# A change to a kernel

A Trainium2 kernel in Tile. Each change is traced through the code before it is run; then its result is given, and at the end why.

## The inputs

From the reference program:

~~~python
D_MODEL = 1024
BATCH = 1
SEQ = 512
DEPTH = 2
N_MIXERS = 2
HEAD_DIM = 64
A_Q_HEADS = 12
A_KV_HEADS = 4
A_GROUP = A_Q_HEADS // A_KV_HEADS
WINDOW = 128
BLOCK = 128
SPAN = BLOCK + 2 * WINDOW
B_HEADS = 12
GRID_W = 64
NB_ROWS_MAX = 8
NB_COLS = 16
MEM_HEADS = 4
MEM_LEN = 256
N_BUCKETS = 32
MAX_DISTANCE = 128
D_FF = -(-8 * D_MODEL // (3 * 256)) * 256
RMS_EPS = 1e-6
A_IN = (A_Q_HEADS + 2 * A_KV_HEADS + MEM_HEADS) * HEAD_DIM
B_IN = (3 * B_HEADS + MEM_HEADS) * HEAD_DIM
MIX_WIDTH = (A_Q_HEADS + MEM_HEADS) * HEAD_DIM
NEG = -1e30
DEPTH_2 = 1
CHUNK = 64
RWKV_HEAD_DIM = 64
RWKV_WIDTH = D_MODEL
RWKV_HEADS = RWKV_WIDTH // RWKV_HEAD_DIM
CONV_WIDTH = D_MODEL
CONV_KERNEL = 31
DECAY_LORA = D_MODEL // 16
A_LORA = D_MODEL // 16
V_LORA = D_MODEL // 32
G_LORA = D_MODEL // 8
D_FF_2 = -(-8 * D_MODEL // (3 * 256)) * 256
N_IN_COLS = 3 * RWKV_WIDTH + 2 * CONV_WIDTH + 2 * D_MODEL
LN_EPS = 1e-5
GN_EPS = 64e-5
_drawn_inputs = setup_inputs
def setup_inputs(seed=0):
    out = dict(first_inputs(seed))
    for name, value in second_inputs(seed + 1).items():
        if name != "x":
            out[name + "_2"] = value
    return out
def setup_inputs(seed=0):
    import zlib
    import numpy as np
    out = dict(_drawn_inputs(seed))
    spreads = {}
    factors = {'sink_a': 8.0,
     'post_ffn_norm_2': 3.04,
     'decay_w1_2': 3.373,
     'decay_w2_2': 3.676,
     'gn_w_2': 4.063,
     'gn_b_2': 48.262,
     'conv_b_2': 8.0,
     'conv_ln_b_2': 36.916,
     'conv_ln_w_2': 5.798}
    for name, (base, spread) in spreads.items():
        noise = np.random.default_rng([zlib.crc32(name.encode()), seed]).standard_normal(out[name].shape)
        drawn = base * np.exp(spread * noise) if base else spread * noise
        out[name] = __import__('jax').numpy.asarray(drawn.astype(out[name].dtype))
    for name, factor in factors.items():
        out[name] = (out[name] * factor).astype(out[name].dtype)
    return out
~~~

## The kernel

This version passes the check below. Parts that the changes do not touch are left out, as marked.

~~~python
import math
from contextlib import ExitStack
import numpy as np
import concourse.bass as bass
import concourse.tile as tile
from concourse import mybir
from concourse.masks import make_identity
from concourse._compat import with_exitstack
F32 = mybir.dt.float32
F32R = mybir.dt.float32r
BF16 = mybir.dt.bfloat16
AF = mybir.ActivationFunctionType
ALU = mybir.AluOpType
AX = mybir.AxisListType
PSUM = bass.MemoryType.PSUM
DRAM = bass.MemoryType.DRAM
P = 128
T = 512
D = 1024
KD = D // P
NB = T // P
FF = 2816
KF = FF // P
HD = 64
NEG = -1e30
EPS = 1e-6
# ... lines 27 to 57 left out
def _constants():
    oh, mask = _t5_onehot()
    i = np.arange(P)
    blk = (i[:, None] // 64 == i[None, :] // 64).astype(np.float32)
    t = np.arange(64)
    tri = np.concatenate([i[:, None] % 64 < t[None, :], i[:, None] % 64 <= t[None, :]], 1).astype(np.float32)
    return {"c_t5_oh": oh, "c_t5_mask": mask, "c_nb_mask": _nb_masks(), "c_blk": blk, "c_tri": tri}
# ... lines 65 to 67 left out
def tile_two_blocks(ctx: ExitStack, tc: tile.TileContext, A, out, stop=99):
    nc = tc.nc
    const = ctx.enter_context(tc.tile_pool(name="const", bufs=1))
    dram = ctx.enter_context(tc.tile_pool(name="dram", bufs=1, space=DRAM))
    big = ctx.enter_context(tc.tile_pool(name="big", bufs=1))
    st = ctx.enter_context(tc.tile_pool(name="st", bufs=4))
    psp = ctx.enter_context(tc.tile_pool(name="psp", bufs=1, space=PSUM))
    ident = const.tile([P, P], F32, name="ident")
    make_identity(nc, ident)
    neg_half = const.tile([P, 1], F32, name="neg_half")
    nc.gpsimd.memset(neg_half, -0.5)
    xs = dram.tile([T, D], F32, name="xs")
    xs2 = dram.tile([T, D], F32, name="xs2")
    nbd = dram.tile([3, P, 12, 256], F32, name="nbd")
    hT_h = big.tile([P, KD, T], F32R, name="hT_h")
    hT_l = big.tile([P, KD, T], F32R, name="hT_l")
    S = Ctx()
    PS_BUFS = {"ps": 5, "po": 2, "pd": 1}
    def pst(tag="ps"):
        return psp.tile([P, T], F32, tag=tag, name=tag, bufs=PS_BUFS[tag])
    W = {}
    def weight_pools(es, raw, split_):
        W.update(raw=es.enter_context(tc.tile_pool(name="wr", bufs=raw)),
                 h=es.enter_context(tc.tile_pool(name="wh", bufs=split_)),
                 l=es.enter_context(tc.tile_pool(name="wl", bufs=split_)))
    def norm_pools(es):
        S.gp = es.enter_context(tc.tile_pool(name="gp", bufs=2))
        S.xp = es.enter_context(tc.tile_pool(name="xp", bufs=2))
    def wload(src, a, b, views=None):
        raw = W["raw"].tile([P, a, b], F32, tag="raw", name="raw")
        nc.sync.dma_start(raw, src)
        h = W["h"].tile([P, a, b], F32R, tag="wh", name="wh")
        l = W["l"].tile([P, a, b], F32R, tag="wl", name="wl")
        for to, fr in views or ((lambda t: t, lambda t: t),):
            nc.scalar.activation(to(h), fr(raw), AF.Copy)
            nc.vector.tensor_tensor(to(l), fr(raw), to(h).bitcast(F32), ALU.subtract)
        return h, l
    def wcols(w, k0, nk, c0, nc_):
        return w[k0 * P : (k0 + nk) * P, c0 : c0 + nc_].rearrange("(k p) c -> p k c", p=P)
    def mm3(ps, lh, ll, rh, rl, start, stop):
        nc.tensor.matmul(ps, lhsT=lh, rhs=rh, start=start, stop=False)
        nc.tensor.matmul(ps, lhsT=lh, rhs=rl, start=False, stop=False)
        nc.tensor.matmul(ps, lhsT=ll, rhs=rh, start=False, stop=stop)
    def split(h, l, src, view=None):
        nc.scalar.activation(h, src, AF.Copy)
        nc.vector.tensor_tensor(l, src, h.bitcast(F32), ALU.subtract)
    def gload(g):
        t = S.gp.tile([P, D], F32, tag="g", name="g")
        nc.scalar.dma_start(t, g[None, :].to_broadcast([P, D]))
        return t
    def rstd_of(src):
        junk = S.xp.tile([P, D], BF16, tag="junk", name="junk", bufs=1)
        ss = st.tile([P, 2], F32, tag="ss", name="ss")
        for i, a in enumerate(src):
            nc.scalar.activation(junk[:, i * T : i * T + a.shape[-1]], a, AF.Square, scale=1.0 / math.sqrt(D),
                                 accum_out=ss[:, i : i + 1])
        r = st.tile([P, 1], F32, tag="rstd", name="rstd")
        if len(src) == 2:
            nc.gpsimd.tensor_scalar(r, ss[:, 0:1], ss[:, 1:2], EPS, ALU.add, ALU.add)
        else:
            nc.gpsimd.tensor_scalar(r, ss[:, 0:1], EPS, None, ALU.add)
        nc.gpsimd.tensor_tensor(r, r, neg_half, ALU.pow)
        return r
    def norm_T(xt, g, dst, defer=False):
        r = rstd_of([xt])
        hn = S.xp.tile([P, D], F32, tag="hn", name="hn", bufs=HN_BUFS)
        for j in range(2):
            js = slice(j * T, (j + 1) * T)
            nc.vector.scalar_tensor_tensor(hn[:, js], xt[:, js], r, g[:, js], ALU.mult, ALU.mult)
        def rest():
            for j in range(2):
                ps = pst()
                for k in range(4):
                    nc.tensor.transpose(ps[:, k * P : (k + 1) * P], hn[:, j * T + k * P : j * T + (k + 1) * P], ident)
                for h, l, f in dst(j):
                    split(h, l, f(ps))
        return rest if defer else rest()
    HN_BUFS = 1
    def dst_plain(tb, H=None):
        h, l = H or (hT_h, hT_l)
        def f(j):
            sl = (slice(None), slice(4 * j, 4 * j + 4), slice(tb * P, tb * P + P))
            return [(h[sl], l[sl], lambda a: a.rearrange("p (k t) -> p k t", k=4))]
        return f
    def dst_unperm(b):
        def f(j):
            def v(t):
                return t[:, 4 * j : 4 * j + 4, :].rearrange("p k (r w) -> p k r w", w=64)[:, :, :, 16 * b : 16 * b + 16]
            return [(v(hT_h), v(hT_l), lambda a: a.rearrange("p (k r c) -> p k r c", k=4, r=8))]
        return f
    def dst_keytiles(tb):
        def f(j):
            res = []
            for r in range(2):
                def full(t, r=r):
                    return t[:, 4 * j : 4 * j + 4, :384].rearrange(
                        "p k (t r c) -> p k t r c", t=3, c=16)[:, :, :, 2 * tb + r, :]
                def edge(t, r=r):
                    return t[:, 4 * j : 4 * j + 4, 384:].rearrange(
                        "p k (t r c) -> p k t r c", t=2, c=8)[:, :, :, 2 * tb + r, :]
                def row(a, r=r):
                    return a.rearrange("p (k r w) -> p k r w", k=4, r=2)[:, :, r, :]
                res.append((full(hT_h), full(hT_l),
                            lambda a, row=row: row(a)[:, :, 8:56].rearrange("p k (t c) -> p k t c", c=16)))
                res.append((edge(hT_h), edge(hT_l),
                            lambda a, row=row: row(a).rearrange("p k (g c) -> p k g c", c=8)[:, :, ::7, :]))
            return res
        return f
    def rows_plain(t, tb):
        return t[tb * P : (tb + 1) * P, :]
    def rows_perm(t, b):
        return t.rearrange("(r w) d -> r w d", w=64)[:, 16 * b : 16 * b + 16, :]
    def residual(ps, tb, g_post, g_next, src, rows_in, rows_out, dst, dest=None):
        xt = S.xp.tile([P, D], F32, tag="xt", name="xt")
        nc.sync.dma_start(xt, rows_in(src, tb))
        r = rstd_of(ps)
        tmp = S.xp.tile([P, D], F32, tag="hn", name="tmp", bufs=HN_BUFS)
        for j in range(2):
            js = slice(j * T, (j + 1) * T)
            nc.vector.tensor_tensor(tmp[:, js], ps[j], g_post[:, js], ALU.mult)
        nc.vector.scalar_tensor_tensor(xt, tmp, r, xt, ALU.mult, ALU.add)
        nc.scalar.dma_start(rows_out(xs if dest is None else dest, tb), xt)
        if dst is None:
            return lambda: None
        return norm_T(xt, g_next, dst(tb), defer=True)
    TAIL = 4
    def proj_units(ws, early=False):
        ps = [pst() for _ in ws]
        for c in (slice(0, 384), slice(384, T)) if early else (slice(0, T),):
            for o, (h, l) in zip(ps, ws):
                for k in range(KD):
                    mm3(o[:, c], h[:, k, :], l[:, k, :], hT_h[:, k, c], hT_l[:, k, c], k == 0, k == KD - 1)
        return ps
    def ffn(wg, wu, wd, finish, early=True, mid=None):
        with ExitStack() as es:
            ffp = es.enter_context(tc.tile_pool(name="ff", bufs=1))
            fT = ffp.tile([P, KF, T], F32, name="fT")
            for f in range(KF):
                gh, gl = wload(wcols(wg, 0, KD, f * P, P), KD, P)
                uh, ul = wload(wcols(wu, 0, KD, f * P, P), KD, P)
                ps = proj_units([(gh, gl), (uh, ul)], f == 0 and early)
                sg = ffp.tile([P, T], F32, tag="sg", name="sg", bufs=2)
                nc.scalar.activation(sg, ps[0], AF.Silu)
                nc.vector.tensor_tensor(fT[:, f, :], sg, ps[1], ALU.mult)
            if mid is not None:
                mid()
            fsp = es.enter_context(tc.tile_pool(name="fs", bufs=TAIL + 1))
            def stat(k):
                fh = fsp.tile([P, T], F32R, tag="fh", name="fh")
                fl = fsp.tile([P, T], F32R, tag="fl", name="fl")
                split(fh, fl, fT[:, k, :])
                return fh, fl
            rows_proj(KF, wd, stat, finish, TAIL)
    def rows_proj(nk, w, stat, finish, tail_n):
        tags = ["ps"] * 5 + ["po"] * 2 + ["pd"]
        acc = [[pst(tags[2 * tb + n]) for n in range(2)] for tb in range(NB)]
        def step(k, tb, fh, fl, wh, wl):
            for n in range(2):
                mm3(acc[tb][n],
                    fh[:, tb * P : (tb + 1) * P], fl[:, tb * P : (tb + 1) * P],
                    wh[:, 0, n * T : (n + 1) * T], wl[:, 0, n * T : (n + 1) * T],
                    k == 0, k == nk - 1)
        tail = []
        for k in range(nk):
            a = (*stat(k), *wload(wcols(w, k, 1, 0, D), 1, D))
            if k < nk - tail_n:
                for tb in range(NB):
                    step(k, tb, *a)
            else:
                tail.append((k, a))
        pend = None
        for tb in range(NB):
# ... lines 240 to 245 left out
    def mem_kv(i, g):
        S.memk = mkv.tile([P, 2, 256], F32, tag="memk", name="memk")
        S.memv = mkv.tile([P, 2, 256], F32, tag="memv", name="memv")
        with tc.tile_pool(name="mk", bufs=1) as mp:
            mT_h = mp.tile([P, KD, 256], F32R, name="mT_h")
            mT_l = mp.tile([P, KD, 256], F32R, name="mT_l")
            for mb in range(2):
                xt = S.xp.tile([P, D], F32, tag="xt", name="xt")
                nc.sync.dma_start(xt, A["mem"][0, mb * P : (mb + 1) * P, :])
                norm_T(xt, g, dst_plain(mb, (mT_h, mT_l)))
            w = A["w_mem_kv"][i]
            ps = pst()
            for f in range(2):
                h, l = wload(wcols(w, 0, KD, f * P, P), KD, P)
                for k in range(KD):
                    mm3(ps[:, f * 256 : f * 256 + 256], h[:, k, :], l[:, k, :],
                        mT_h[:, k, :], mT_l[:, k, :], k == 0, k == KD - 1)
            nc.scalar.activation(S.memk, ps.rearrange("p (f c) -> p f c", f=2), AF.Copy)
            ps = [pst(), pst()]
            for q in range(2):
                h, l = wload(wcols(w, 4 * q, 4, 256, 256), 4, 256)
                for kk in range(4):
                    k = 4 * q + kk
                    for mb in range(2):
                        mm3(ps[mb][:, :256],
                            mT_h[:, k, mb * P : (mb + 1) * P], mT_l[:, k, mb * P : (mb + 1) * P],
                            h[:, kk, :], l[:, kk, :], k == 0, k == KD - 1)
            for mb in range(2):
                nc.scalar.activation(S.memv[:, mb], ps[mb][:, :256], AF.Copy)
    def col_alt(o, s, lhsT, rhs, start, stop):
        nc.tensor.matmul(o[64 * s : 64 * s + 64], lhsT=lhsT, rhs=rhs, start=start, stop=stop,
                         tile_position=(0, 64 * s))
    def mem_attention(i, qmT, b, ap):
        nm = st.tile([P, 2, 2], F32, tag="nm", name="nm")
        sm = st.tile([P, 2, 2], F32, tag="sm", name="sm")
        pr = ap.tile([P, 2, 2, 256], F32, tag="prm", name="prm", bufs=1)
        for s in range(2):
            ps = pst()
            for hp in range(2):
                nc.tensor.matmul(ps[:, hp * 256 : hp * 256 + 256],
                                 lhsT=qmT[64 * s : 64 * s + 64, hp, b * P : (b + 1) * P],
                                 rhs=S.memk[64 * s : 64 * s + 64, hp, :], start=True, stop=True)
            nc.vector.tensor_reduce(nm[:, s], ps.rearrange("p (s k) -> p s k", s=2), AX.X, ALU.max, negate=True)
            for hp in range(2):
                nc.scalar.activation(pr[:, s, hp, :], ps[:, hp * 256 : hp * 256 + 256], AF.Exp,
                                     bias=nm[:, s, hp : hp + 1], accum_out=sm[:, s, hp : hp + 1])
        nc.vector.reciprocal(sm, sm)
        for s in range(2):
            for hp in range(2):
                nc.vector.tensor_scalar(pr[:, s, hp, :], pr[:, s, hp, :], sm[:, s, hp : hp + 1], None, ALU.mult)
        yield
        pso = pst("pd")
        for hp in range(2):
            pt_ps = pst()
            for s in range(2):
                for j in range(2):
                    nc.tensor.transpose(pt_ps[:, (2 * j + s) * P : (2 * j + s + 1) * P],
                                        pr[:, s, hp, j * P : (j + 1) * P], ident)
            pt = ap.tile([P, 4, P], F32, tag="ptm", name="ptm", bufs=1)
            nc.scalar.activation(pt, pt_ps.rearrange("p (a b) -> p a b", a=4), AF.Copy)
            for j in range(2):
                for s in range(2):
                    col_alt(pso[:, hp * P : (hp + 1) * P], s, S.memv[:, j, (2 * hp + s) * HD : (2 * hp + s + 1) * HD],
                            pt[:, 2 * j + s, :], j == 0, j == 1)
        ts_ = slice(b * P, (b + 1) * P)
        split(hT_h[:, 6:8, ts_], hT_l[:, 6:8, ts_], pso[:, :256].rearrange("p (k t) -> p k t", k=2))
    def attention(b, grp, ap, nk, score, bias, init, values, wide, extra=None):
        nkt = nk // P
        pr = ap.tile([P, 6, nk], F32, tag="pr", name="pr", bufs=2)
        nm = st.tile([P, 6], F32, tag="nm6", name="nm6")
        sm = st.tile([P, 6], F32, tag="sm6", name="sm6")
# ... lines 317 to 325 left out
        if extra is not None:
            den = st.tile([P, 6], F32, tag="den", name="den")
# ... lines 328 to 336 left out
        for kt in range(nkt):
            for s in range(2):
# ... lines 339 to 341 left out
                pt = ap.tile([P, 384], F32, tag="pt", name="pt", bufs=PT_BUFS)
# ... lines 343 to 356 left out
        ts_ = slice(b * P, (b + 1) * P)
        split(hT_h[:, 3 * grp : 3 * grp + 3, ts_], hT_l[:, 3 * grp : 3 * grp + 3, ts_],
              pso[:, :384].rearrange("p (k t) -> p k t", k=3))
    def pipeline(units):
        prev = pend = None
        for u, after in [*units, (None, None)]:
            if u is not None:
                next(u)
            if prev is not None:
                next(prev[0], None)
                if pend is not None:
                    pend()
                    pend = None
                if prev[1] is not None:
                    pend = prev[1]()
            prev = (u, after) if u is not None else None
        pend()
    PT_BUFS = 4
    def out_proj(w_res, tb, finish):
        ps = [pst("po"), pst("po")]
        for k in range(KD):
            wh, wl = w_res[k]
            for n in range(2):
                mm3(ps[n],
                    hT_h[:, k, tb * P : (tb + 1) * P], hT_l[:, k, tb * P : (tb + 1) * P],
                    wh[:, 0, n * T : (n + 1) * T], wl[:, 0, n * T : (n + 1) * T], k == 0, k == KD - 1)
        return finish(ps, tb)
    def proj_T(w, cols, evac):
        for i, c0 in enumerate(cols):
            evac(i, proj_units([wload(wcols(w, 0, KD, c0, P), KD, P)])[0])
    def emit_dbg(t_src):
        nc.sync.dma_start(out, t_src)
    def neighbourhood_bias():
        WP = 497
        nbs = dram.tile([16, 12, WP], F32, name="nbs")
        with tc.tile_pool(name="nb", bufs=1) as np_:
            R = np_.tile([12, 481], F32, name="R")
            nc.gpsimd.memset(R, 0.0)
            nc.scalar.dma_start(R[:, 8:473], A["rpb_b"][0].rearrange("h a b -> h (a b)"))
            nc.scalar.dma_start(bass.AP(nbs.tensor, nbs.offset, [[WP, 12], [12 * WP + 1, 16], [1, 481]]),
                                R[:, None, :].to_broadcast([12, 16, 481]))
            mask = np_.tile([P, 3, 2, 16], F32, name="mask")
            nc.scalar.dma_start(mask, A["c_nb_mask"])
            for h0 in range(0, 12, 4):
                raw = np_.tile([P, 4, 264], F32, tag="nraw", name="nraw")
                for r in range(8):
                    src = bass.AP(nbs.tensor, nbs.offset + h0 * WP + 15 + (7 - r) * 31,
                                  [[12 * WP, 16], [WP, 4], [1, 249]])
                    nc.scalar.dma_start(raw[16 * r : 16 * r + 16, :, :249], src)
                for j in range(3):
                    var = np_.tile([P, 4, 2, P], F32, tag="nvar", name="nvar")
                    for t in range(2):
                        e = {(0, 0): 0, (2, 1): 1}.get((j, t))
                        if e is None:
                            o, n, sl, ms = 16 * t, 16, slice(0, P), mask[:, j, t, :]
                        else:
                            o, n, sl, ms = 8 + 8 * e, 8, slice(64 * e, 64 * e + 64), mask[:, j, t, 8 * e : 8 * e + 8]
                            nc.gpsimd.memset(var[:, :, t, 64 - 64 * e : 128 - 64 * e], NEG)
                        nc.gpsimd.tensor_tensor(
                            var[:, :, t, sl].rearrange("p h (r c) -> p h r c", c=n),
                            raw[:, :, o : o + 248].rearrange("p h (r c) -> p h r c", c=31)[:, :, :, :n],
                            ms[:, None, None, :].to_broadcast([P, 4, 8, n]), ALU.add)
                    nc.scalar.dma_start(nbd[j][:, h0 : h0 + 4, :], var.rearrange("p h t k -> p h (t k)"))
    with ExitStack() as es:
        norm_pools(es)
        weight_pools(es, 2, 8)
        mkv = es.enter_context(tc.tile_pool(name="mkv", bufs=1))
        g = gload(A["norm_mix_pre"][0])
        for tb in range(NB):
            xt = S.xp.tile([P, D], F32, tag="xt", name="xt")
            nc.sync.dma_start(xt, A["x"][0, tb * P : (tb + 1) * P, :])
            norm_T(xt, g, dst_plain(tb))
        t5d = dram.tile([32, 12, 512], F32, name="t5d")
        with tc.tile_pool(name="t5", bufs=1) as tp:
            oh = tp.tile([32, 512], F32, name="oh")
            nc.scalar.dma_start(oh, A["c_t5_oh"])
            tab = tp.tile([32, 12], F32, name="tab")
            nc.scalar.dma_start(tab, A["t5_table"])
            msk = tp.tile([12, 512], F32, name="msk")
            nc.scalar.dma_start(msk, A["c_t5_mask"])
            ps = pst()
            nc.tensor.matmul(ps[:12, :], lhsT=tab, rhs=oh, start=True, stop=True)
            f = tp.tile([12, 512], F32, name="f")
            nc.vector.tensor_tensor(f, ps[:12, :], msk, ALU.add)
            dst = bass.AP(t5d.tensor, t5d.offset, [[512, 12], [12 * 512 + 1, 31], [1, 511]])
            nc.scalar.dma_start(dst, f[:, None, :511].to_broadcast([12, 31, 511]))
            dst = bass.AP(t5d.tensor, t5d.offset + 31 * (12 * 512 + 1), [[512, 12], [1, 480]])
            nc.scalar.dma_start(dst, f[:, :480])
        mem_kv(0, gload(A["norm_mem"][0]))
        with tc.tile_pool(name="a0", bufs=1) as ap:
            qT = ap.tile([P, 6, T], F32, name="qT")
            kT = ap.tile([P, 2, T], F32, name="kT")
            qmT = ap.tile([P, 2, T], F32, name="qmT")
            v = ap.tile([P, NB, 256], F32, name="v")
            bias = ap.tile([P, 12, 384], F32, name="bias")
            sink = ap.tile([P, 12], F32, name="sink")
            nsink = ap.tile([P, 12], F32, name="nsink")
# ... lines 454 to 456 left out
                src = bass.AP(t5d.tensor, t5d.offset + 127 - 32 * a, [[12 * 512, 32], [512, 12], [1, 384]])
                nc.scalar.dma_start(bias[32 * a : 32 * a + 32], src)
            w = A["w_in_a"][0]
            def q_view(s):
                return (lambda t: t.rearrange("p k (g s d) -> p k g s d", g=3, s=2)[:, :, :, s],
                        lambda t: t.rearrange("p k (s g d) -> p k g s d", g=3, s=2)[:, :, :, s])
            q_views = (q_view(0), q_view(1))
            for kp in range(2):
                pss = [pst() for _ in range(3)]
                for q in range(4):
                    h, l = wload(wcols(w, 2 * q, 2, 384 * kp, 384), 2, 384, views=q_views)
                    for kk in range(2):
                        k = 2 * q + kk
                        for g_ in range(3):
                            cs = slice(g_ * P, (g_ + 1) * P)
                            mm3(pss[g_], h[:, kk, cs], l[:, kk, cs],
                                hT_h[:, k, :], hT_l[:, k, :], k == 0, k == KD - 1)
                for g_ in range(3):
                    nc.scalar.activation(qT[:, 3 * kp + g_, :], pss[g_], AF.Copy, scale=0.125)
            proj_T(w, [768, 896], lambda i, o: nc.scalar.activation(kT[:, i, :], o, AF.Copy))
            pss = [pst() for _ in range(NB)]
            for q in range(2):
                h, l = wload(wcols(w, 4 * q, 4, 1024, 256), 4, 256)
                for kk in range(4):
                    k = 4 * q + kk
                    for tb in range(NB):
                        mm3(pss[tb][:, :256],
                            hT_h[:, k, tb * P : (tb + 1) * P], hT_l[:, k, tb * P : (tb + 1) * P],
                            h[:, kk, :], l[:, kk, :], k == 0, k == KD - 1)
            for tb in range(NB):
                nc.scalar.activation(v[:, tb, :], pss[tb][:, :256], AF.Copy)
            proj_T(w, [1280, 1408], lambda i, o: nc.scalar.activation(qmT[:, i, :], o, AF.Copy, scale=0.125))
            g_post = gload(A["norm_mix_post"][0])
            g_ffn = gload(A["norm_ffn_pre"][0])
            def wout0(k):
                if k >= 6:
                    return wload(wcols(A["w_out"][0], k, 1, 0, D), 1, D)
                kp, g_ = k // 3, k % 3
                src = A["w_out"][0][384 * kp : 384 * kp + 384, :].rearrange("(s g d) c -> g s d c", s=2, g=3)[g_]
                return wload(src, 1, D)
            w_res = [wout0(k) for k in range(KD)]
            def fin(ps, tb):
                return residual(ps, tb, g_post, g_ffn, A["x"][0], rows_plain, rows_plain, dst_plain)
            def head(kp, g_, s):
                return (2 * kp + s) * 3 + g_
            def unit(i, kp):
                lo_, hi_ = max(0, i - 1), min(NB - 1, i + 1)
                nk = (hi_ - lo_ + 1) * P
                off = (lo_ - (i - 1)) * P
                def score(o, g_, s):
                    half = slice(64 * s, 64 * s + 64)
                    nc.tensor.matmul(o, lhsT=qT[half, 3 * kp + g_, i * P : (i + 1) * P],
                                     rhs=kT[half, kp, lo_ * P : (hi_ + 1) * P], start=True, stop=True)
                return attention(i, kp, ap, nk, score,
                                 lambda g_, s: bias[:, head(kp, g_, s), off : off + nk],
                                 lambda g_, s: nsink[:, head(kp, g_, s) : head(kp, g_, s) + 1],
                                 lambda kt, g_, s: v[:, lo_ + kt, (2 * kp + s) * HD : (2 * kp + s + 1) * HD],
                                 True, sink[:, 6 * kp : 6 * kp + 6])
            units = []
            for i in range(NB):
                units += [(mem_attention(0, qmT, i, ap), None), (unit(i, 0), None),
                          (unit(i, 1), lambda i=i: out_proj(w_res, i, fin))]
            pipeline(units)
        if stop == 1:
            emit_dbg(xs)
            return
        g_post = gload(A["norm_ffn_post"][0])
        g_next = gload(A["norm_mix_pre"][1])
        wgu = A["w_gu"][0]
        ffn(wgu[:, :FF], wgu[:, FF:], A["w_down"][0],
            lambda ps, tb: residual(ps, tb, g_post, g_next, xs, rows_plain, rows_plain, dst_keytiles),
            mid=neighbourhood_bias)
        if stop == 2:
            emit_dbg(xs)
            return
        mem_kv(1, gload(A["norm_mem"][1]))
        with tc.tile_pool(name="a1", bufs=1) as ap:
            qT = ap.tile([P, 6, T], F32, name="qT1")
            kT = ap.tile([P, 6, T], F32, name="kT1")
            qmT = ap.tile([P, 2, T], F32, name="qmT1")
            v = ap.tile([P, NB, 768], F32, name="v1")
            w = A["w_in_b"][0]
            def q_evac(dst, i, o):
                d4 = dst[:, i, :].rearrange("p (b r c) -> p b r c", b=4, c=16)
                full = o[:, :384].rearrange("p (t r c) -> p t r c", t=3, c=16)
                nc.scalar.activation(d4[:, 0:3, :, 8:16], full[:, :, :, 0:8], AF.Copy, scale=0.125)
                nc.scalar.activation(d4[:, 1:4, :, 0:8], full[:, :, :, 8:16], AF.Copy, scale=0.125)
                edge = o[:, 384:].rearrange("p (t r c) -> p t r c", t=2, c=8)
                nc.scalar.activation(d4[:, 0, :, 0:8], edge[:, 0], AF.Copy, scale=0.125)
                nc.scalar.activation(d4[:, 3, :, 8:16], edge[:, 1], AF.Copy, scale=0.125)
            proj_T(w, [P * i for i in range(6)], lambda i, o: q_evac(qT, i, o))
            proj_T(w, [768 + P * i for i in range(6)], lambda i, o: nc.scalar.activation(kT[:, i, :], o, AF.Copy))
            for c0, cw, nk_ in ((0, 512, 2), (512, 256, 4)):
                pss = [pst() for _ in range(NB)]
                for q in range(KD // nk_):
                    h, l = wload(wcols(w, nk_ * q, nk_, 1536 + c0, cw), nk_, cw)
                    for kk in range(nk_):
                        k = nk_ * q + kk
                        for tb in range(NB):
                            mm3(pss[tb][:, :cw],
                                hT_h[:, k, tb * P : (tb + 1) * P], hT_l[:, k, tb * P : (tb + 1) * P],
                                h[:, kk, :], l[:, kk, :], k == 0, k == KD - 1)
                for tb in range(NB):
                    nc.scalar.activation(v[:, tb, c0 : c0 + cw], pss[tb][:, :cw], AF.Copy)
            proj_T(w, [2304, 2432], lambda i, o: q_evac(qmT, i, o))
            g_post = gload(A["norm_mix_post"][1])
            g_ffn = gload(A["norm_ffn_pre"][1])
            w_res = [wload(wcols(A["w_out"][1], k, 1, 0, D), 1, D) for k in range(KD)]
            def fin1(ps, tb):
                return residual(ps, tb, g_post, g_ffn, xs, rows_perm, rows_perm, dst_plain, dest=xs2)
            tiles = {0: (3, 0), 1: (0, 1), 2: (1, 2), 3: (2, 3)}
            def head(q3, g_, s):
                return 2 * (3 * q3 + g_) + s
            def unit1(b, q3, bias):
                def score(o, g_, s):
                    half, j = slice(64 * s, 64 * s + 64), 3 * q3 + g_
                    for t in range(2):
                        kt = tiles[b][t]
                        nc.tensor.matmul(o[:, t * P : (t + 1) * P], lhsT=qT[half, j, b * P : (b + 1) * P],
                                         rhs=kT[half, j, kt * P : (kt + 1) * P], start=True, stop=True)
                return attention(b, q3, ap, 256, score,
                                 lambda g_, s: bias[:, head(q3, g_, s), :], lambda g_, s: 3e38,
                                 lambda kt, g_, s: v[:, tiles[b][kt], head(q3, g_, s) * HD : (head(q3, g_, s) + 1) * HD],
                                 False)
            def units():
                bias = None
                for b in range(NB):
                    yield mem_attention(1, qmT, b, ap), None
                    if b != 2:
                        bias = ap.tile([P, 12, 256], F32, tag="nbb", name="nbb")
                        nc.scalar.dma_start(bias, nbd[{0: 0, 1: 1, 3: 2}[b]])
                    yield unit1(b, 0, bias), None
                    yield unit1(b, 1, bias), lambda b=b: out_proj(w_res, b, fin1)
            pipeline(units())
        if stop == 3:
            emit_dbg(xs2)
            return
        g_post = gload(A["norm_ffn_post"][1])
        g_next = gload(A["pre_mix_norm_2"][0])
        wgu = A["w_gu"][1]
        ffn(wgu[:, :FF], wgu[:, FF:], A["w_down"][1],
            lambda ps, tb: residual(ps, tb, g_post, g_next, xs2, rows_perm, rows_perm, dst_unperm, dest=xs))
        if stop == 4:
            emit_dbg(xs)
            return
    CST = math.exp(-0.5)
    NC_ = 8
    C = 64
    G2 = lambda n: A[n + "_2"][0]
    w_in = G2("w_in")
    yd = dram.tile([D, T], F32, name="yd")
    bvd = dram.tile([D, T], F32, name="bvd")
    abd = dram.tile([P, 32, 32], F32, name="abd")
    ttd = dram.tile([P, 32, 32], F32, name="ttd")
    with ExitStack() as es:
        weight_pools(es, 2, 2)
        mp = es.enter_context(tc.tile_pool(name="mp", bufs=1))
        cs = es.enter_context(tc.tile_pool(name="cs", bufs=2))
        VEC = ["mu_r", "mu_k", "mu_v", "mu_w", "mu_a", "mu_g", "decay_w0", "a_0", "k_k", "k_a", "r_k",
               "gn_w", "gn_b", "conv_b", "conv_ln_w", "conv_ln_b"]
        prm = mp.tile([P, 16, KD], F32, name="prm")
        dwc = mp.tile([P, 31, KD], F32, name="dwc")
        der = mp.tile([P, 4, KD], F32, name="der")
        with tc.tile_pool(name="vr", bufs=1) as vp_:
            vr = vp_.tile([P, P], F32, name="vr")
# ... lines 622 to 630 left out
            d1 = vp_.tile([124, 2, P], F32, name="d1")
# ... lines 632 to 638 left out
        V_ = {n: prm[:, i, :] for i, n in enumerate(VEC)}
        nc.vector.tensor_scalar(der[:, 0:3, :], prm[:, 0:3, :], -1.0, 1.0, ALU.mult, ALU.add)
        nc.vector.tensor_scalar(der[:, 3, :], V_["k_a"], -1.0, 1.0, ALU.mult, ALU.add)
        blk = mp.tile([P, P], F32, name="blk")
        nc.scalar.dma_start(blk, A["c_blk"])
        tri = mp.tile([P, P], F32, name="tri")
        nc.scalar.dma_start(tri, A["c_tri"])
        blkm = mp.tile([P, P], F32, name="blkm")
        nc.vector.tensor_scalar(blkm, blk, 1.0 / 64, None, ALU.mult)
        oneD = mp.tile([P, P], F32, name="oneD")
        nc.vector.memset(oneD, 1.0 / D)
        smask = mp.tile([P, T], BF16, name="smask")
# ... lines 651 to 654 left out
        lo = mp.tile([P, 4, T], F32R, name="lo")
        acc = mp.tile([P, KD, T], F32, name="acc")
        def col_rstd(sq_of, ntile, rhs, eps, op, n, expand):
# ... lines 658 to 663 left out
            r = st.tile([P, 8], F32, tag="r8", name="r8")
# ... lines 665 to 672 left out
        def big_tile(tag, shape, dt=F32):
            return mp.tile(shape, dt, tag=tag, name=tag)
# ... lines 675 to 678 left out
        for c0, c1, n, m in spl:
# ... lines 680 to 685 left out
        with ExitStack() as es2:
            el = es2.enter_context(tc.tile_pool(name="el", bufs=1))
            def et(tag, n=T, bufs=1):
                return el.tile([P, n], F32, tag=tag, name=tag, bufs=bufs)
            def shifted(src, scale=None, **kw):
                sh = et("t1", T + 2)
                nc.gpsimd.memset(sh[:, 0:1], 0.0)
                nc.scalar.activation(sh[:, 1 : T + 1], src, AF.Copy, **({} if scale is None else {"scale": scale}))
                return sh[:, 0:T]
# ... lines 695 to 708 left out
            X = SV = BKT = RB = AB = D2 = None
            def half_tiles():
                Xs = [big_tile(f"X{q}", [P, 2, NC_, 2, P]) for q in range(2)]
                ra = big_tile("RA", [P, 2, 4, NC_, C])
                return (lambda j: Xs[j // 2][:, j % 2], big_tile("SV", [P, 4, NC_, 2, C]),
                        big_tile("BKT", [P, 4, NC_, 2, C]), ra[:, 0], ra[:, 1], big_tile("D2", [P, 4, NC_]))
            def chunks(t):
                return t.rearrange("p (c t) -> p c t", t=C)
            def pair(hf, jj):
                j = 4 * hf + jj
                fs = slice(j * P, (j + 1) * P)
                def one(v):
                    return V_[v][:, j : j + 1]
                outs = [proj_units([wload(wcols(w_in, 0, KD, i * D + j * P, P), KD, P)])[0] for i in range(3)]
                raw = W["raw"].tile([P, P], F32, tag="raw", name="raw")
                nc.sync.dma_start(raw[:64], G2("decay_w2")[:, fs])
                nc.sync.dma_start(raw[64:], G2("a_2")[:, fs])
                h = W["h"].tile([P, P], F32R, tag="wh", name="wh")
                l = W["l"].tile([P, P], F32R, tag="wl", name="wl")
# ... lines 728 to 732 left out
                rk = el.tile([P, 2, T + 2 * C], F32, tag="rk", name="rk")
# ... lines 734 to 744 left out
                le = el.tile([P, 2, 520], F32, tag="pr", name="le")
                lc = le[:, 0, :T]
                nc.vector.tensor_tensor_scan(lc, smask, ls, 0.0, ALU.mult, ALU.add)
                mid = st.tile([P, NC_], F32, tag="mid", name="mid")
# ... lines 749 to 755 left out
                dd = st.tile([P, NC_], F32, tag="dd", name="dd")
# ... lines 757 to 777 left out
                bk = el.tile([P, NC_, 3, C], F32, tag="bk", name="bk")
# ... lines 779 to 797 left out
                bbk = el.tile([P, 2, T + 2 * C], F32, tag="rk", name="bbk")
# ... lines 799 to 828 left out
            def solve(hf):
# ... lines 830 to 836 left out
                at = el.tile([P, 32, 32], F32, tag="bk", name="at")
                nc.sync.dma_start(at, abd)
                tt = el.tile([P, 32, 32], F32, tag="rk", name="tt")
                nc.gpsimd.memset(tt, 0.0)
                nc.gpsimd.memset(tt.rearrange("p a b -> p (a b)")[:, ::33], 1.0)
                pr = el.tile([P, 31 * 31], F32, tag="pr", name="pr")
# ... lines 843 to 852 left out
                t11 = el.tile([P, 32, 32], F32, tag="bk", name="t11")
                rr = el.tile([P, 32, 32], F32, tag="rk", name="rr")
# ... lines 855 to 872 left out
            def chain(hf):
# ... lines 874 to 876 left out
                for c in range(NC_):
                    pw, pu, py, pS = [pst(t_)[:, 0:256].rearrange("p (j v) -> p j v", v=C)
                                      for t_ in ("po", "po", "pd", "ps")]
                    W_ = cs.tile([P, 4, C], F32, tag="W", name="W")
# ... lines 881 to 885 left out
                    if c < NC_ - 1:
                        ds_ = cs.tile([P, 4, C], F32, tag="ds", name="ds")
# ... lines 888 to 912 left out
            def post(hf):
                for jj in range(4):
# ... lines 915 to 921 left out
                    yc = cs.tile([P, T], F32, tag="yc", name="yc", bufs=1)
                    nc.vector.tensor_tensor(yc, y, ps, ALU.subtract)
                    sq = cs.tile([P, T], F32, tag="ysq", name="ysq", bufs=1)
# ... lines 925 to 928 left out
                    bv = cs.tile([P, T], F32, tag="ysq", name="ybv", bufs=1)
# ... lines 930 to 933 left out
            def conv(f):
                ps = proj_units([wload(wcols(w_in, 0, KD, (3 + i) * D + f * P, P), KD, P) for i in range(2)])
                sgm = cs.tile([P, T], F32, tag="csg", name="csg", bufs=1)
                nc.scalar.activation(sgm, ps[1], AF.Sigmoid)
                c = cs.tile([P, 30 + T], F32, tag="c", name="c", bufs=2)
                nc.gpsimd.memset(c[:, :30], 0.0)
                nc.vector.tensor_tensor(c[:, 30:], ps[0], sgm, ALU.mult)
                nc.vector.tensor_scalar(acc[:, f, :], c[:, 0:T], dwc[:, 0, f : f + 1], V_["conv_b"][:, f : f + 1],
                                        ALU.mult, ALU.add)
                for t in range(1, 31):
                    nc.vector.scalar_tensor_tensor(acc[:, f, :], c[:, t : t + T], dwc[:, t, f : f + 1], acc[:, f, :],
                                                   ALU.mult, ALU.add)
# ... lines 946 to 960 left out
        with tc.tile_pool(name="ct", bufs=1) as ctp:
            ct_h = ctp.tile([P, KD, T], F32R, name="ct_h")
# ... lines 963 to 968 left out
            def sq_of(f):
                sq = cs.tile([P, T], F32, tag="csg", name="lsq", bufs=1)
                nc.scalar.activation(sq, acc[:, f, :], AF.Square)
                return sq
            ex = cs.tile([P, T], F32, tag="yc", name="lex", bufs=1)
# ... lines 974 to 986 left out
            def gated(f, w, xh, xl, zc):
                ps = [pst(), pst()]
                for o, w_, c0, h_, l_ in ((ps[0], w, f * P, xh, xl), (ps[1], w_in, zc + f * P, hT_h, hT_l)):
                    h, l = wload(wcols(w_, 0, KD, c0, P), KD, P)
                    for k in range(KD):
                        mm3(o, h[:, k, :], l[:, k, :], h_[:, k, :], l_[:, k, :], k == 0, k == KD - 1)
                sgm = cs.tile([P, T], F32, tag="csg", name="zsg", bufs=1)
                nc.scalar.activation(sgm, ps[1], AF.Sigmoid)
                return ps[0], sgm
# ... lines 996 to 998 left out
            for f in range(KD):
                yv = cs.tile([P, T], F32, tag="ysq", name="yv", bufs=1)
                nc.sync.dma_start(yv, yd[f * P : (f + 1) * P, :])
                split(yT_h[:, f, :], yT_l[:, f, :], yv)
            for f in range(KD):
                p_, z_ = gated(f, G2("w_rwkv_out"), yT_h, yT_l, 5 * D)
                m = cs.tile([P, T], F32, tag="yc", name="m", bufs=1)
# ... lines 1006 to 1020 left out
        g_post = gload(G2("post_ffn_norm"))
        ffn(G2("ffn_w_gate"), G2("ffn_w_up"), G2("ffn_w_down"),
            lambda ps, tb: residual(ps, tb, g_post, None, xs2, rows_plain, rows_plain, None, dest=out))
_INS = ['x', 'mem', 'w_in_a', 'sink_a', 'w_in_b', 'rpb_b', 't5_table', 'w_mem_kv', 'w_out', 'w_gu', 'w_down',
# ... lines 1025 to 1029 left out
def kernel(**inputs):
# ... lines 1031 to 1036 left out
    for name, a in host.items():
        arrays[f"in_{name}"] = a
        args[name] = nc.dram_tensor(f"in_{name}", a.shape, mybir.dt.from_np(a.dtype), kind="ExternalInput").ap()
    out = nc.dram_tensor("out_x", (1, T, D), F32, kind="ExternalOutput").ap()
# ... lines 1041 to 1045 left out
~~~

## The check

Each version is built for the chip and then run in the instruction-level simulator with its race detector on. The run must end, and the outputs must be finite and agree with the reference within bounds. A version can fail by a data race, a semaphore race, a deadlock, NaN or inf, wrong values, a read of memory that it has not written, or a refusal by the build. The simulator fills memory that was never written with NaN and refuses most reads of bytes that still belong to an earlier tile. Tile gives a tile its slot at its first write; tiles of one tag take their slots in the order in which the code first writes them, while other ready work may be reordered; a deadlock over slots is found when the kernel is built.

## Change 1, to the kernel above

~~~diff
--- before.py
+++ after.py
@@ -142,37 +142,23 @@
                 for h, l, f in dst(j):
                     split(h, l, f(ps))
         return rest if defer else rest()
-    HN_BUFS = 1
+    HN_BUFS = 2
     def dst_plain(tb, H=None):
         h, l = H or (hT_h, hT_l)
         def f(j):
             sl = (slice(None), slice(4 * j, 4 * j + 4), slice(tb * P, tb * P + P))
             return [(h[sl], l[sl], lambda a: a.rearrange("p (k t) -> p k t", k=4))]
         return f
-    def dst_unperm(b):
-        def f(j):
-            def v(t):
-                return t[:, 4 * j : 4 * j + 4, :].rearrange("p k (r w) -> p k r w", w=64)[:, :, :, 16 * b : 16 * b + 16]
-            return [(v(hT_h), v(hT_l), lambda a: a.rearrange("p (k r c) -> p k r c", k=4, r=8))]
-        return f
-    def dst_keytiles(tb):
-        def f(j):
-            res = []
-            for r in range(2):
-                def full(t, r=r):
-                    return t[:, 4 * j : 4 * j + 4, :384].rearrange(
-                        "p k (t r c) -> p k t r c", t=3, c=16)[:, :, :, 2 * tb + r, :]
-                def edge(t, r=r):
-                    return t[:, 4 * j : 4 * j + 4, 384:].rearrange(
-                        "p k (t r c) -> p k t r c", t=2, c=8)[:, :, :, 2 * tb + r, :]
-                def row(a, r=r):
-                    return a.rearrange("p (k r w) -> p k r w", k=4, r=2)[:, :, r, :]
-                res.append((full(hT_h), full(hT_l),
-                            lambda a, row=row: row(a)[:, :, 8:56].rearrange("p k (t c) -> p k t c", c=16)))
-                res.append((edge(hT_h), edge(hT_l),
-                            lambda a, row=row: row(a).rearrange("p k (g c) -> p k g c", c=8)[:, :, ::7, :]))
-            return res
-        return f
+    TO_KEYS = ((lambda t: t[:, :384].rearrange("p (t r c) -> p r t c", t=3, c=16),
+                lambda t: t.rearrange("p (r w) -> p r w", w=64)[:, :, 8:56].rearrange("p r (t c) -> p r t c", c=16)),
+               (lambda t: t[:, 384:].rearrange("p (e r c) -> p r e c", e=2, c=8),
+                lambda t: t.rearrange("p (r g c) -> p r g c", g=8, c=8)[:, :, ::7, :]))
+    FROM_BLOCKS = ((lambda t: t.rearrange("p (r b c) -> p r b c", b=4, c=16),
+                    lambda t: t.rearrange("p (b r c) -> p r b c", b=4, c=16)),)
+    def rows_keys(t, kt):
+        if kt == 3:
+            return t.rearrange("(r g c) d -> g r c d", g=8, c=8)[::7]
+        return t.rearrange("(r w) d -> r w d", w=64)[:, 8 + 16 * kt : 24 + 16 * kt, :]
     def rows_plain(t, tb):
         return t[tb * P : (tb + 1) * P, :]
     def rows_perm(t, b):
@@ -198,7 +184,7 @@
                 for k in range(KD):
                     mm3(o[:, c], h[:, k, :], l[:, k, :], hT_h[:, k, c], hT_l[:, k, c], k == 0, k == KD - 1)
         return ps
-    def ffn(wg, wu, wd, finish, early=True, mid=None):
+    def ffn(wg, wu, wd, finish, early=True, mid=None, order=None):
         with ExitStack() as es:
             ffp = es.enter_context(tc.tile_pool(name="ff", bufs=1))
             fT = ffp.tile([P, KF, T], F32, name="fT")
@@ -208,7 +194,8 @@
                 ps = proj_units([(gh, gl), (uh, ul)], f == 0 and early)
                 sg = ffp.tile([P, T], F32, tag="sg", name="sg", bufs=2)
                 nc.scalar.activation(sg, ps[0], AF.Silu)
-                nc.vector.tensor_tensor(fT[:, f, :], sg, ps[1], ALU.mult)
+                for dst, src in order or ((lambda t: t, lambda t: t),):
+                    nc.vector.tensor_tensor(dst(fT[:, f, :]), src(sg), src(ps[1]), ALU.mult)
             if mid is not None:
                 mid()
             fsp = es.enter_context(tc.tile_pool(name="fs", bufs=TAIL + 1))
@@ -278,7 +265,7 @@
     def mem_attention(i, qmT, b, ap):
         nm = st.tile([P, 2, 2], F32, tag="nm", name="nm")
         sm = st.tile([P, 2, 2], F32, tag="sm", name="sm")
-        pr = ap.tile([P, 2, 2, 256], F32, tag="prm", name="prm", bufs=1)
+        pr = ap.tile([P, 2, 2, 256], F32, tag="pr", name="prm", bufs=2)
         for s in range(2):
             ps = pst()
             for hp in range(2):
@@ -381,6 +368,17 @@
                     hT_h[:, k, tb * P : (tb + 1) * P], hT_l[:, k, tb * P : (tb + 1) * P],
                     wh[:, 0, n * T : (n + 1) * T], wl[:, 0, n * T : (n + 1) * T], k == 0, k == KD - 1)
         return finish(ps, tb)
+    def v_proj(w, c0, ng, v):
+        hl = [[wload(wcols(w, 4 * q, 4, c0 + 256 * g, 256), 4, 256) for q in range(2)] for g in range(ng)]
+        for tb in range(NB):
+            ts_ = slice(tb * P, (tb + 1) * P)
+            for g in range(ng):
+                ps = pst()
+                for k in range(KD):
+                    h, l = hl[g][k // 4]
+                    mm3(ps[:, :256], hT_h[:, k, ts_], hT_l[:, k, ts_], h[:, k % 4, :], l[:, k % 4, :],
+                        k == 0, k == KD - 1)
+                nc.scalar.activation(v[:, tb, 256 * g : 256 * g + 256], ps[:, :256], AF.Copy)
     def proj_T(w, cols, evac):
         for i, c0 in enumerate(cols):
             evac(i, proj_units([wload(wcols(w, 0, KD, c0, P), KD, P)])[0])
@@ -457,6 +455,7 @@
                 src = bass.AP(t5d.tensor, t5d.offset + 127 - 32 * a, [[12 * 512, 32], [512, 12], [1, 384]])
                 nc.scalar.dma_start(bias[32 * a : 32 * a + 32], src)
             w = A["w_in_a"][0]
+            v_proj(w, 1024, 1, v)
             def q_view(s):
                 return (lambda t: t.rearrange("p k (g s d) -> p k g s d", g=3, s=2)[:, :, :, s],
                         lambda t: t.rearrange("p k (s g d) -> p k g s d", g=3, s=2)[:, :, :, s])
@@ -474,17 +473,6 @@
                 for g_ in range(3):
                     nc.scalar.activation(qT[:, 3 * kp + g_, :], pss[g_], AF.Copy, scale=0.125)
             proj_T(w, [768, 896], lambda i, o: nc.scalar.activation(kT[:, i, :], o, AF.Copy))
-            pss = [pst() for _ in range(NB)]
-            for q in range(2):
-                h, l = wload(wcols(w, 4 * q, 4, 1024, 256), 4, 256)
-                for kk in range(4):
-                    k = 4 * q + kk
-                    for tb in range(NB):
-                        mm3(pss[tb][:, :256],
-                            hT_h[:, k, tb * P : (tb + 1) * P], hT_l[:, k, tb * P : (tb + 1) * P],
-                            h[:, kk, :], l[:, kk, :], k == 0, k == KD - 1)
-            for tb in range(NB):
-                nc.scalar.activation(v[:, tb, :], pss[tb][:, :256], AF.Copy)
             proj_T(w, [1280, 1408], lambda i, o: nc.scalar.activation(qmT[:, i, :], o, AF.Copy, scale=0.125))
             g_post = gload(A["norm_mix_post"][0])
             g_ffn = gload(A["norm_ffn_pre"][0])
@@ -520,16 +508,18 @@
         if stop == 1:
             emit_dbg(xs)
             return
+        def mid0():
+            neighbourhood_bias()
+            mem_kv(1, gload(A["norm_mem"][1]))
         g_post = gload(A["norm_ffn_post"][0])
         g_next = gload(A["norm_mix_pre"][1])
         wgu = A["w_gu"][0]
         ffn(wgu[:, :FF], wgu[:, FF:], A["w_down"][0],
-            lambda ps, tb: residual(ps, tb, g_post, g_next, xs, rows_plain, rows_plain, dst_keytiles),
-            mid=neighbourhood_bias)
+            lambda ps, tb: residual(ps, tb, g_post, g_next, xs, rows_keys, rows_keys, dst_plain),
+            mid=mid0, order=TO_KEYS)
         if stop == 2:
             emit_dbg(xs)
             return
-        mem_kv(1, gload(A["norm_mem"][1]))
         with tc.tile_pool(name="a1", bufs=1) as ap:
             qT = ap.tile([P, 6, T], F32, name="qT1")
             kT = ap.tile([P, 6, T], F32, name="kT1")
@@ -544,20 +534,9 @@
                 edge = o[:, 384:].rearrange("p (t r c) -> p t r c", t=2, c=8)
                 nc.scalar.activation(d4[:, 0, :, 0:8], edge[:, 0], AF.Copy, scale=0.125)
                 nc.scalar.activation(d4[:, 3, :, 8:16], edge[:, 1], AF.Copy, scale=0.125)
+            v_proj(w, 1536, 3, v)
             proj_T(w, [P * i for i in range(6)], lambda i, o: q_evac(qT, i, o))
             proj_T(w, [768 + P * i for i in range(6)], lambda i, o: nc.scalar.activation(kT[:, i, :], o, AF.Copy))
-            for c0, cw, nk_ in ((0, 512, 2), (512, 256, 4)):
-                pss = [pst() for _ in range(NB)]
-                for q in range(KD // nk_):
-                    h, l = wload(wcols(w, nk_ * q, nk_, 1536 + c0, cw), nk_, cw)
-                    for kk in range(nk_):
-                        k = nk_ * q + kk
-                        for tb in range(NB):
-                            mm3(pss[tb][:, :cw],
-                                hT_h[:, k, tb * P : (tb + 1) * P], hT_l[:, k, tb * P : (tb + 1) * P],
-                                h[:, kk, :], l[:, kk, :], k == 0, k == KD - 1)
-                for tb in range(NB):
-                    nc.scalar.activation(v[:, tb, c0 : c0 + cw], pss[tb][:, :cw], AF.Copy)
             proj_T(w, [2304, 2432], lambda i, o: q_evac(qmT, i, o))
             g_post = gload(A["norm_mix_post"][1])
             g_ffn = gload(A["norm_ffn_pre"][1])
@@ -595,7 +574,8 @@
         g_next = gload(A["pre_mix_norm_2"][0])
         wgu = A["w_gu"][1]
         ffn(wgu[:, :FF], wgu[:, FF:], A["w_down"][1],
-            lambda ps, tb: residual(ps, tb, g_post, g_next, xs2, rows_perm, rows_perm, dst_unperm, dest=xs))
+            lambda ps, tb: residual(ps, tb, g_post, g_next, xs2, rows_plain, rows_plain, dst_plain, dest=xs),
+            order=FROM_BLOCKS)
         if stop == 4:
             emit_dbg(xs)
             return
~~~

### Trace

1. The hunks in order.
- `HN_BUFS` 1 to 2: tag "hn" in pool xp (tiles `hn`, `tmp`, 4 KiB each).
- `dst_unperm` and `dst_keytiles` removed; views `TO_KEYS`, `FROM_BLOCKS` and `rows_keys` added.
- `ffn` gains `order`: the write of `fT[:, f, :]` goes through views of `sg` (SBUF) and `ps[1]` (PSUM).
- `mem_attention`: `prm` moves from tag "prm" (bufs 1) to tag "pr" (bufs 2), shared with `attention`.
- `v_proj` added and called before the q projection in both layers; the old v loops are removed. Tags raw, wh, wl, ps.
- `mid0`: `gload` and `mem_kv(1, ...)` move inside the first `ffn`. Tags g, memk, memv, xt, hn, junk, ss, rstd, raw, wh, wl, ps, pool mk.
- First `ffn`: `rows_keys`, `dst_plain`, `TO_KEYS`. Second: `rows_plain`, `dst_plain`, `FROM_BLOCKS`.

2. `TO_KEYS` indices. Token = 64r + w. First pair: destination column 128t + 16r + c receives w = 8 + 16t + c, shape [P, 8, 3, 16] on all three operands. For r=0, t=0, c=0 column 0 gets token 8; for r=7, t=2, c=15 column 383 gets token 503. Second pair: column 384 + 64e + 8r + c receives g = 0 or 7, shape [P, 8, 2, 8]. Together 384 + 128 columns are written, each once. VectorE has one PSUM input, `ps[1]`, and one SBUF input, and dim 0 stays the partition.

3. `rows_keys`. For kt=0..2 the rows are (r, w = 8+16kt .. 23+16kt), 8×16, matching the (r c) order of columns 128kt onward. For kt=3, `[::7]` over g gives (e, r, c), matching 64e + 8r + c. `residual` reads and writes `xs` on the same rows, and the four sets are disjoint. `dst_plain` leaves hT in key order, which the removed `full` and `edge` views produced and which `q_evac` expects.

4. `FROM_BLOCKS`. Entering the second `ffn`, hT is in block order 128b + 16r + c, since `fin1` uses `rows_perm` with `dst_plain`. The destination is 64r + 16b + c, the plain token. `xs2` was written through `rows_perm` at true token rows, so `rows_plain` reads the matching rows. The values line up.

5. `v_proj`. Layer 1 holds 3×2 = 6 pairs of [P, 4, 256] at once, 4 KiB each, against `weight_pools(es, 2, 8)`: 6 ≤ 8. k=0 uses `hl[g][0][:, 0]`, k=5 uses `hl[g][1][:, 1]`, k=7 uses `hl[g][1][:, 3]`, weight rows 896..1023. Columns 1536..2303 fill `v[:, tb, 0:768]`. Each `ps` is one bank, opened by `start=True` at k=0 and evacuated by the copy. No group shares a bank with another open group.

6. Tag "pr", two slots. The order of `pipeline` is next(u), then the second half of prev. Layer 0: mem(0) writes slot A; unit(0,0) writes B, then mem(0) finishes and frees A; unit(0,1) takes A; mem(1) needs the slot of unit(0,0), whose second half was issued earlier. Each new tile waits only on the unit two back. The position of the `yield` in `attention` is in left-out lines. The slot size stays the 9 KiB or 6 KiB of `attention`, above the 4 KiB of `prm`.

7. Tag g has two slots: `S.gp = ... tc.tile_pool(name="gp", bufs=2)`, and `gload` always uses `tag="g"`. The tiles in code order:
- g1 `norm_mix_pre[0]`, g2 `norm_mem[0]`, read early and released.
- g3 `g_post`, g4 `g_ffn` in a0, last read in `fin` for tb=3.
- g5 `g_post = gload(A["norm_ffn_post"][0])`, g6 `g_next = gload(A["norm_mix_pre"][1])`.
- g7 `gload(A["norm_mem"][1])`.

In the passing code g7 is written after `ffn` returns, when every reader of g5 and g6 has been issued. Now `mid0` is defined earlier but called at `mid()` inside `ffn`, after the g5 and g6 loads and before `rows_proj`. Are three g tiles live at once?

8. First writes of one tag follow code order, so g5 and g6 take the two slots and g7 has to wait for a release. g5 is read by `tensor_tensor(tmp[:, js], ps[j], g_post[:, js], ALU.mult)` in `residual`. g6 is read in `norm_T(xt, g_next, dst(tb), defer=True)`. Both are reached through `finish` for tb=0..3, and the last read is at tb=3. So g7 waits on at least the fourth `residual` of this `ffn`. That alone is only a delay, because Tile may reorder ready work. Does `residual` in turn depend on g7?

9. Tag "xt", pool xp with bufs 2. `mem_kv(1)` writes two xt tiles by `nc.sync.dma_start(xt, A["mem"][0, ...])` for mb=0 and mb=1. In code order these now precede the xt tiles of `residual`, so they take both slots. Each is released only after `scalar_tensor_tensor(hn[:, js], xt[:, js], r, g[:, js], ...)` in `norm_T`, where g is g7. `residual` for tb=0 begins with `nc.sync.dma_start(xt, rows_in(src, tb))` and finds no slot until g7 has landed.

10. Can g5 be released without xt? Its readers write `tmp`, tag "hn", now two slots. In code order the `hn` tiles of `mem_kv(1)` come before every `tmp`, and their first write reads g7. So the first `tmp` cannot be written before g7 lands, and `HN_BUFS = 2` does not change that order. g6 is read together with the residual's `xt`, which step 9 blocks. Neither slot of g is freed.

11. The cycle also runs through the weights. The wh/wl tiles of `mem_kv(1)`, four pairs, are written before those of `rows_proj`, and their matmuls read `mT_h` and `mT_l`, which come from `hn` and so from g7. With 8 slots and 4 held, `rows_proj` has 4 left for its 22 loads. More directly, the "ps" tiles of `mem_kv(1)` are first written before the five "ps" accumulators `acc`, and the first of them is the transpose of `hn`. So `acc[0]` cannot start. The chain is: g7 waits for g5 or g6 to be released, those wait for `residual`, `residual` waits for `acc`, xt and `tmp`, and all three wait for g7. The call of `finish` sits in left-out lines of `rows_proj`, but every line of `rows_proj` follows `mid()`.

12. Remaining places. `S.memk` and `S.memv` have one slot each, and their layer-0 readers end in a0, so the move costs nothing there. Space: hn adds 4 KiB for the whole block, and pool mk (16 KiB) now sits beside pool ff (44 + 4 KiB). A partial sum in KiB: big 32, gp 8, xp 18, wr 8, wh and wl 64, mkv 4, ff 48, then the larger of mk 16, nb and fs 20, giving about 203. Pool a0 at its peak: 134 plus qT 12, kT 4, qmT 4, v 4, bias 18, pr 18, pt 6, ptm 2 gives 202, with prm gone and hn added, no net growth. The Trainium skill, "SBUF — State Buffer", gives about 208 KiB usable. The ffn phase grows from about 199 to 203. In bytes: 137216 + 49152 + 20480 = 206848, plus const about 550 and st, against about 208 KiB. That leaves about 5.5 KB for the small st tiles.

13. Weighing. The layouts of steps 2 to 4, `v_proj` and the shared "pr" tag hold. A refusal for space is possible but the printed sum fits. The cycle of steps 8 to 11 holds on every schedule, since it follows from two g slots and the first-write order within each tag. The forecast is a deadlock over slots, found when the kernel is built.

Verdict before the run: it deadlocks (chance of passing: 4 in 100).

### Result

The version deadlocked.

~~~text
DeadlockException: Deadlock detected!
Tile xt_4534 (needed by I-4535, InstDMACopy from kernel.py::168) is waiting for a slot of tag 'xt' (without tag= or offset=, a tile's tag is its name) of pool 'xp' (bufs=2); all of that tag's slots are held by xt_3670, xt_3695.
Tile g_3661 (needed by I-3662, InstDMACopy from kernel.py::116) is waiting for a slot of tag 'g' (without tag= or offset=, a tile's tag is its name) of pool 'gp' (bufs=2); all of that tag's slots are held by g_2073, g_2075.
Tile wh_4000 (needed by I-4002, InstActivation from kernel.py::102) is waiting for a slot of tag 'wh' (without tag= or offset=, a tile's tag is its name) of pool 'wh' (bufs=8); all of that tag's slots are held by wh_3723, wh_3753, wh_3786, wh_3816, wh_3864, wh_3898, wh_3932, wh_3966.
Tile raw_4066 (needed by I-4067, InstDMACopy from kernel.py::98) is waiting for a slot of tag 'raw' (without tag= or offset=, a tile's tag is its name) of pool 'wr' (bufs=2); all of that tag's slots are held by raw_3998, raw_4032.
If the tiles on a line above must be live at the same time, raise bufs= for their tag or give some of them another tag.
  line 1021, in kernel: with tile.TileContext(nc) as tc:
~~~

## Trying a fix

Steps 7 to 11 found this cycle. `g_3661` is g7 of `mem_kv(1, ...)`, `g_2073` and `g_2075` are g5 and g6, `xt_3670` and `xt_3695` are its two mem tiles, and `xt_4534` is the one in `residual`. The norm_mem vector has to precede one of those two.

~~~diff
--- before.py
+++ after.py
@@ -511,5 +511,6 @@
         def mid0():
             neighbourhood_bias()
-            mem_kv(1, gload(A["norm_mem"][1]))
+            mem_kv(1, g_mem)
+        g_mem = gload(A["norm_mem"][1])
         g_post = gload(A["norm_ffn_post"][0])
         g_next = gload(A["norm_mix_pre"][1])
~~~

`g_mem` and `g_post` take the two slots; `g_next` waits only for the norms of `mem_kv(1, g_mem)`, which need nothing from `residual`. The xt, weight and ps tiles then drain in code order. No bytes are added, whereas a third g slot would put a1's printed sum of 210944 at 215040, past about 208 KiB. Left are a fault in the new row views, above all the four-dimensional `rows_keys` of kt=3, or a wait in left-out lines. Chance of passing: 88 in 100.

The patched version was refused by the build.

~~~text
ValueError: Unable to balance aps with more than 3 dims for APs xt_4717 and xs_76 with shapes [128, 1, 1, 1024] and [2, 8, 8, 1024]; aps [[1024, 128], [1, 1], [1, 1], [1, 1024]] and [[57344, 2], [65536, 8], [1024, 8], [1, 1024]]
  Generated at kernel.py:168
  line 1022, in kernel: with tile.TileContext(nc) as tc:
~~~

### A second try, on top of the first

The slot deadlock is no longer reported; a fault that it hid now shows. The message pairs `xt_4717`, with 128 rows, against `xs_76` viewed as [2, 8, 8, 1024]. That is `rows_keys` for kt=3: `[::7]` over g steps 7·8·1024 = 57344, r steps 65536 and c 1024, so with d it needs four dimensions, and balancing accepts three. Change 1 added this view. The views for kt=0..2 are [8, 16, 1024], the form that `rows_perm` already passes. The load of `xt` is named; the store through `rows_out` in `residual` has the same shape. A repair can move each edge by itself: rows 64e to 64e+63 of `xt` against a [8, 8, 1024] view. Splitting in `residual` covers both transfers and keeps the key order.

~~~diff
--- before.py
+++ after.py
@@ -160,4 +160,8 @@
             return t.rearrange("(r g c) d -> g r c d", g=8, c=8)[::7]
         return t.rearrange("(r w) d -> r w d", w=64)[:, 8 + 16 * kt : 24 + 16 * kt, :]
+    def row_parts(t, rows):
+        if len(rows.shape) < 4:
+            return [(t, rows)]
+        return [(t[64 * e : 64 * e + 64, :], rows[e]) for e in range(2)]
     def rows_plain(t, tb):
         return t[tb * P : (tb + 1) * P, :]
@@ -166,5 +170,6 @@
     def residual(ps, tb, g_post, g_next, src, rows_in, rows_out, dst, dest=None):
         xt = S.xp.tile([P, D], F32, tag="xt", name="xt")
-        nc.sync.dma_start(xt, rows_in(src, tb))
+        for part, rows in row_parts(xt, rows_in(src, tb)):
+            nc.sync.dma_start(part, rows)
         r = rstd_of(ps)
         tmp = S.xp.tile([P, D], F32, tag="hn", name="tmp", bufs=HN_BUFS)
@@ -173,5 +178,6 @@
             nc.vector.tensor_tensor(tmp[:, js], ps[j], g_post[:, js], ALU.mult)
         nc.vector.scalar_tensor_tensor(xt, tmp, r, xt, ALU.mult, ALU.add)
-        nc.scalar.dma_start(rows_out(xs if dest is None else dest, tb), xt)
+        for part, rows in row_parts(xt, rows_out(xs if dest is None else dest, tb)):
+            nc.scalar.dma_start(rows, part)
         if dst is None:
             return lambda: None
~~~

Each kt=3 transfer becomes two of [64, 1024] against [8, 8, 1024], three dimensions as in `rows_perm`. Row 64e + 8r + c still meets token 64r + 56e + c, so values are unchanged, and the halves name disjoint rows. No tile or byte is added. What remains is a later fault not yet reached, such as the PSUM views of `TO_KEYS` or `FROM_BLOCKS`, or the a1 space total, which the change leaves as it was: `prm` drops 4 KiB and hn adds 4. Chance of passing: 88 in 100.

The patched version passed the check.

The pass shows both refusals gone: the slot cycle and the four-dimensional view. The patched version was not run on a chip. For the check, the patch cures both. It keeps all that the change moved. It gives up loading `g_next` before `mem_kv(1, g_mem)` has read `g_mem`. The first try's "has to precede one of those two" is too strong: a tag of its own for the vector would break the cycle too, and in a pool that closes before a1 it would add no bytes to a1.

## Why change 1 failed

The rule stands in the check: tiles of one tag are first written in code order, and a tag holds no more of them at once than its `bufs`. A tile whose slot holders are released only by work that needs that same tile can never be written. In the original kernel `mem_kv(1, ...)` stood after `ffn`, so every reader of `g_post` and `g_next` preceded the third load and depended on none of it.

The second fault has another rule, given by the build's message: the two sides of one DMA must balance in at most three dimensions. Before the change `residual` used only `rows_plain` and `rows_perm`. The views of `rows_perm` are [8, 16, 1024], within that limit.

On a chip. The build stops while the instructions are being ordered, so no program exists and nothing reaches a chip.

The trace in hindsight. The forecast was right, by the real cause. Step 7 raised the third live g tile; steps 8 to 10 closed the cycle, step 9 through xt. Step 11's count, 4 plus 4 of 8 wh slots, fits the eight holders.

Step 3's row order holds, but it did not count the dimensions of the `[::7]` view. The deadlock hid that second refusal until the first try. The patched version keeps the view and indexes it per edge.

Step 12 is 1 KiB above its own listed terms in two places: "giving about 203" and "grows from about 199 to 203". nb is 1924 + 384 + 4224 + 4096 bytes, about 10.4 KiB, so the sum goes from 198 to 202. The step also leaves out pool a1, the larger phase: 134 + 72 = 206 KiB, or 210944 bytes, as much as before the change. With const at about 550 bytes, a1 leaves about 1.5 KB for the st tiles, not the 5.5 KB of step 12.

Step 6 rested partly on left-out lines of `attention`, step 11 on those of `rows_proj`. The patched version passed with `TO_KEYS`, `FROM_BLOCKS`, `v_proj`, the shared "pr" tag and the pool sizes in place, though no run tested one of them alone.

To carry over. When a block is moved earlier, into the middle of another phase, count for each tag it allocates the tiles already written and not yet last read, against `bufs`. Then check whether the holders' last readers wait for the moved block, by a result of it or by a slot of any tag that it now takes first. When a row view is new, count also the dimensions that its DMA needs once its two sides are balanced against each other.
